# A change to a kernel

A Trainium2 kernel in Tile. Each change is traced through the code before it is run; then its result is given, and at the end why.

## The inputs

From the reference program:

~~~python
D_MODEL = 1024
BATCH = 1
SEQ = 512
DEPTH = 1
CHUNK = 64
Q_BLOCK = 128
EPS = 1e-6
D_FF = 2816
N_MOD = 9
GDN_HEADS = 4
GDN_DK = 128
GDN_DV = 128
CONV_K = 4
MLA_HEADS = 4
MLA_NOPE = 128
MLA_ROPE = 64
MLA_V = 128
MLA_Q_LORA = 384
MLA_KV_LORA = 256
ROPE_BASE = 10000.0
GDN_WIDTH = GDN_HEADS * GDN_DV
MLA_WIDTH = MLA_HEADS * MLA_V
MIX_WIDTH = GDN_WIDTH + MLA_WIDTH
IN_SPLITS = (GDN_HEADS * GDN_DK,
             GDN_HEADS * GDN_DK,
             GDN_WIDTH,
             GDN_WIDTH,
             GDN_HEADS,
             GDN_HEADS,
             MLA_Q_LORA,
             MLA_KV_LORA,
             MLA_ROPE)
N_IN = sum(IN_SPLITS)
IN_OFFSETS = tuple(int(o) for o in np.cumsum(IN_SPLITS)[:-1])
kernel_name = "hybrid_gdn_mla_macaron_adaln_block"
~~~

The reference program's inputs, by name, type and shape:

~~~text
x: float32 [1, 512, 1024]
c: float32 [1, 1024]
positions: int32 [1, 512]
w_ada: float32 [1, 1024, 9216]
b_ada: float32 [1, 9216]
ffn1_w_in: float32 [1, 1024, 5632]
ffn1_w_out: float32 [1, 2816, 1024]
w_in: float32 [1, 1024, 2760]
gdn_conv_w: float32 [1, 4, 1536]
gdn_a_log: float32 [1, 4]
gdn_dt_bias: float32 [1, 4]
gdn_norm_w: float32 [1, 128]
mla_q_norm_w: float32 [1, 384]
mla_w_uq: float32 [1, 384, 768]
mla_kv_norm_w: float32 [1, 256]
mla_w_ukv: float32 [1, 256, 1024]
qkn_q_nope: float32 [1, 128]
qkn_q_rope: float32 [1, 64]
qkn_k_nope: float32 [1, 128]
qkn_k_rope: float32 [1, 64]
mla_out_norm_w: float32 [1, 128]
w_out: float32 [1, 1024, 1024]
ffn2_w_in: float32 [1, 1024, 5632]
ffn2_w_out: float32 [1, 2816, 1024]
~~~

## The kernel

This version passes the check below. Parts that the changes do not touch are left out, as marked.

~~~python
import math
from contextlib import contextmanager
import numpy as np
import concourse.bass as bass
import concourse.tile as tile
from concourse import mybir
from concourse.masks import make_identity
from concourse._compat import with_exitstack
F32 = mybir.dt.float32
F32R = mybir.dt.float32r
I32 = mybir.dt.int32
AF = mybir.ActivationFunctionType
ALU = mybir.AluOpType
AX = mybir.AxisListType
P = 128
NT = 512
D = 1024
KT = D // P
NB = NT // P
DFF = 2816
FT = DFF // P
# ... lines 22 to 28 stand in the diff
    while gens:
        for g in list(gens):
            if next(g, "end") == "end":
                gens.remove(g)
def of(go):
    if isinstance(go, tuple):
        go[0]()
        yield
        go[1]()
    else:
        go()
class Side:
    def __init__(self, wide=1):
        self.todo, self.open, self.wide, self.at = [], [], wide, 0
    def add(self, *gens):
        self.todo.extend(gens)
    def step(self, n=1):
        for _ in range(n):
            while len(self.open) < self.wide and self.todo:
                self.open.append(self.todo.pop(0))
            if not self.open:
                return
            self.at %= len(self.open)
            if next(self.open[self.at], "end") == "end":
                self.open.pop(self.at)
            else:
                self.at += 1
    def flush(self):
        while self.open or self.todo:
            self.step()
class Rates:
    def __init__(self, sides, rates):
        self.sides, self.rates, self.at = sides, rates, 0
    def step(self, n=1):
        self.at += n
        for side, r in zip(self.sides, self.rates):
            side.step(int(self.at * r + .01) - int((self.at - n) * r + .01))
class Block:
    def __init__(self, ctx, tc, ins, out):
# ... lines 68 to 70 left out
        self.wp = ctx.enter_context(tc.tile_pool(name="wp", bufs=4))
        self.slots = ctx.enter_context(tc.tile_pool(name="slots", bufs=56))
        self.late = None
# ... lines 74 to 82 left out
    def slot(self, dt=F32, s="s", late=False):
        pool = self.slots if not (late and self.late) else self.late
        return pool.tile([P, NT], dt, tag="slot", name=self.name(s))
# ... lines 86 to 90 left out
    def acc(self):
        return self.psa.tile([P, NT], F32, tag="a", name=self.name("pa"))
    def aux(self):
        return self.psb.tile([P, NT], F32, tag="b", name=self.name("pb"))
    def load(self, dst, src):
        return self.nc.sync.dma_start(dst, src)
    @contextmanager
    def traced(self):
# ... lines 99 to 101 left out
        found += every[next(k for k in reversed(range(len(every))) if every[k] is last) + 1:]
# ... lines 103 to 115 left out
    def matmuls_in_order(self, after=None):
# ... lines 117 to 138 left out
    def rsqrt(self, v, n, y=None, t=None):
# ... lines 140 to 149 left out
        for _ in range(3):
# ... lines 151 to 154 left out
    def split_w(self, raw, hi, lo, dma=False):
        self.nc.scalar.copy(hi, raw)
        if dma:
            self.nc.scalar.activation(lo, raw, AF.Copy, scale=-1.0)
            self.nc.gpsimd.dma_start(lo.bitcast(F32), raw, accum_op=ALU.add)
            return
        self.nc.vector.tensor_tensor(out=lo, in0=raw, in1=hi.bitcast(F32), op=ALU.subtract)
    def w_tiles(self):
        t = lambda dt, tag: self.wp.tile([P, 8, P], dt, tag=tag, name=self.name(tag))
        return t(F32, "wr"), t(F32R, "wh"), t(F32R, "wl")
    def unit(self, src, kts=8, dma=False):
        raw, hi, lo = self.w_tiles()
        self.load(raw[:, :kts, :], src.rearrange("(k p) f -> p k f", p=P))
        self.split_w(raw[:, :kts, :], hi[:, :kts, :], lo[:, :kts, :], dma)
        return hi, lo
    def unit_wide(self, src, dma=False):
        raw, hi, lo = self.w_tiles()
        self.load(raw.rearrange("p (k e) f -> p k (e f)", k=4), src.rearrange("(k p) f -> p k f", p=P))
# ... lines 173 to 175 left out
    def unit_krab(self):
# ... lines 177 to 179 left out
        self.load(raw[:, :, 0:64], w[:, 2696:2760].rearrange("(k p) f -> p k f", p=P))
        self.load(raw[:, :, 64:72], w[:, 2048:2056].rearrange("(k p) f -> p k f", p=P))
        self.split_w(raw, hi, lo)
        return hi, lo
    def plan_units(self):
        ins = self.ins
        cols = lambda w, c, dma=False: self.specs.append(lambda: self.unit(w[:, c:c + P], dma=dma))
        def up(w1, f0, f1, dma=False):
            for f in range(f0, f1):
                cols(w1, f * P, dma)
                cols(w1, DFF + f * P, dma)
# ... lines 191 to 198 left out
        for r in (4, 0):
            for t in range(0, KT, 2):
# ... lines 201 to 205 left out
    def next_unit(self, ahead=1):
        self.prefetch(1 + ahead)
        return self.ready.pop(0)
    def mm3(self, out, wh, wl, xh, xl, start, stop):
        mm = self.nc.tensor.matmul
        mm(out, wh, xh, start=start, stop=False)
        mm(out, wh, xl, start=False, stop=False)
        mm(out, wl, xh, start=False, stop=stop)
    def dense(self, p, unit, xs, ts=slice(0, NT), k0=0, k1=KT, last=KT - 1, off=0):
        hi, lo = unit
# ... lines 216 to 218 left out
    def setup(self):
        nc, ins = self.nc, self.ins
        self.vecs = self.slot(s="vecs")[:, :P]
        self.load(self.vecs[72:80, :], ins["c"].rearrange("o (t p) -> (o t) p", p=P))
        self.load(self.vecs[0:72, :], ins["b_ada"].rearrange("o (t p) -> (o t) p", p=P))
        xd = ins["x"][0]
        self.xtok = [[self.slot(s="xt") for _ in range(2)] for _ in range(NB)]
        for b in range(NB):
            for j in range(2):
                self.load(self.xtok[b][j], xd[b * P:(b + 1) * P, j * NT:(j + 1) * NT])
# ... lines 229 to 235 left out
    def phase0(self, tail):
        nc = self.nc
        xall = self.const([P, KT, NT], s="xT")
        self.xT = [xall[:, t, :] for t in range(KT)]
# ... lines 240 to 243 left out
        self.sc = self.const([P, 8], s="sc")
        nc.scalar.activation(self.sc, pv[:, 72:80], AF.Silu)
# ... lines 246 to 254 left out
        tiles = [(b, j) for b in range(NB) for j in range(2)]
        for b, j in tiles:
            nc.scalar.activation(self.slot(s="jk"), self.xtok[b][j], AF.Square, accum_out=ss[:, 2 * b + j:2 * b + j + 1])
        for i in (2, 0, 1, 3):
            raw(*tiles[i])
# ... lines 260 to 262 left out
        for i in (4, 5, 6):
            raw(*tiles[i])
        unread = self.aux()
        for _ in range(2):
            nc.tensor.matmul(unread, self.ident, self.xtok[0][0], start=True, stop=True)
        self.c1, self.c2 = self.const([P, KT], s="sh"), self.const([P, KT], s="s1")
        self.new_h()
        self.new_sums(self.c1)
        self.tm = [self.slot(s="tm") for _ in range(KT)]
# ... lines 272 to 288 left out
        raw0, wh, wl = (x[:, :6, :] for x in loads[0][1])
        w = wh, wl
        nc.scalar.copy(wh, raw0)
# ... lines 292 to 297 left out
        hh, hl = self.h[0]
        nc.scalar.activation(hh, t, AF.Identity, scale=self.c2[:, 0:1], bias=self.c1[:, 0:1])
        nc.vector.tensor_scalar(out=m, in0=t, scalar1=self.c2[:, 0:1], scalar2=None, op0=ALU.mult)
        nc.vector.scalar_tensor_tensor(out=hl, in0=m, scalar=self.c1[:, 0:1], in1=hh.bitcast(F32), op0=ALU.add,
                                       op1=ALU.subtract)
# ... lines 303 to 308 stand in the diff
            if kt + 2 < KT:
                loads.append(self.phase0_load(kt + 2))
            if kt == 0:
                for j in range(6):
                    nc.tensor.matmul(pu[j], hi[:, j, :], xh, start=True, stop=False)
                rb = self.spread_diag(dg, NB)
            for j in range(6):
                if j == 0 and more:
                    cols = self.phase0_cols(kt + 1, loads[kt + 1][0])
                    if kt > 0:
                        w = weights(kt + 1)
                if j == 2 and more:
                    columns(kt + 1, *cols)
# ... lines 322 to 330 stand in the diff
                    self.mm3(pu[j], hi[:, j, :], lo[:, j, :], xh, xl, False, kt == KT - 1)
                else:
                    nc.tensor.matmul(pu[j], hi[:, j, :], xl, start=False, stop=False)
                    nc.tensor.matmul(pu[j], lo[:, j, :], xh, start=False, stop=False)
        return pu
    def phase0_load(self, kt):
        a1, win = self.ins["w_ada"][0], self.ins["ffn1_w_in"][0]
        a = self.p0.tile([P, KT, 2, P], F32, tag="ar", name=self.name("ar"))
        w = self.w_tiles()
        def ada():
            for m in range(2):
                self.load(a[:, :, m, :], a1[:, m * D + kt * P:m * D + (kt + 1) * P].rearrange("(k p) n -> p k n", p=P))
        ada()
        self.loaded = self.load(w[0][:, :6, :].rearrange("p (m j) f -> p m (j f)", m=2),
                  win[kt * P:(kt + 1) * P, :].rearrange("p (m f) -> p m f", m=2)[:, :, :384])
        return a, w
    def phase0_cols(self, kt, a):
        nc = self.nc
        pg = self.aux()
        for q in range(4):
            for e in range(2):
                kc = 2 * q + e
                nc.tensor.matmul(pg[32 * q:32 * q + 32, :256], self.sc[:, kc:kc + 1].to_broadcast([P, 32]),
                                 a[:, kc], start=(e == 0), stop=(e == 1), tile_position=(0, 32 * q))
        sg = self.slot(s="sg")[:, :256]
        nc.scalar.copy(sg, pg[:, :256])
        return sg, pg
    def new_h(self):
        self.h = [(self.slot(F32R, "hh"), self.slot(F32R, "hl")) for _ in range(KT)]
# ... lines 360 to 369 left out
    def spread_diag(self, dg, n):
# ... lines 371 to 374 left out
        nc.scalar.copy(rb[:, :n * P], pr[:, :n * P])
        return rb
    def modulate(self, kts, ts, rb, scale, shift, kept=None):
        nc = self.nc
        w = ts.stop - ts.start
        def low(kt, t):
            hh, hl = self.h[kt]
            nc.vector.scalar_tensor_tensor(out=hl[:, ts], in0=t, scalar=shift[:, kt:kt + 1],
                                           in1=hh[:, ts].bitcast(F32), op0=ALU.add, op1=ALU.subtract)
        last = None
        for kt in kts:
            t = kept[kt][:, ts] if kept else self.slot(s="hm")[:, :w]
            nc.vector.scalar_tensor_tensor(out=t, in0=self.xT[kt][:, ts], scalar=scale[:, kt:kt + 1], in1=rb[:, :w],
# ... lines 388 to 393 left out
    def square_in(self, t, ts, acc):
        nc = self.nc
        w = ts.stop - ts.start
        if t == 0:
            nc.scalar.activation(acc[:, ts], self.xT[t][:, ts], AF.Square)
# ... lines 399 to 401 left out
        eng = nc.gpsimd if w < NT and ts.start == 0 else nc.vector
        eng.tensor_tensor(out=acc[:, ts], in0=acc[:, ts], in1=sq[:, :w], op=ALU.add)
    def norm_half(self, half, acc, j, keep=False):
        ts = slice(half * HALF, half * HALF + HALF)
        dg = self.rstd_diag(self.colsum(acc[:, ts]))
        yield
        rb = self.spread_diag(dg, HALF // P)
        for k in range(0, KT, 2):
            self.modulate(range(k, k + 2), ts, rb, self.mod[j + 1], self.mod[j], self.tm if keep else None)
            yield
    def first_units(self, n, nb, lead, marks):
        units = [self.next_unit(ahead=0) for _ in range(n)]
        ps = [self.acc() for _ in range(n)]
        first = [(kt, i) for kt in range(KT) for i in range(lead)] + [(kt, i) for i in range(lead, n) for kt in range(KT)]
        mm = self.nc.tensor.matmul
        lag = 4
        def low(i, kt, ts):
            mm(ps[i][:, ts], units[i][1][:, kt, :], self.h[kt][0][:, ts], start=False, stop=kt == KT - 1)
        with self.matmuls_in_order(self.last_mm):
            ts = slice(0, HALF)
            for at, (kt, i) in enumerate(first):
                if i:
# ... lines 424 to 428 left out
                    if kt == KT - 1:
                        for k in range(KT - lag, KT):
# ... lines 431 to 433 left out
                if at in marks:
                    next(nb, None)
            drain(nb)
# ... lines 437 to 441 left out
            ts = slice(HALF, NT)
            for kt in range(KT):
# ... lines 444 to 451 left out
            nc.tensor.matmul(pc[:, b:b + 1], sq[:, b * P:(b + 1) * P], self.ones[:, 0:1], start=True, stop=True)
        return pc[:, :n]
    def rms_cols(self, v, n, width):
        nc = self.nc
# ... lines 456 to 462 stand in the diff
        tiles, accs = {}, []
        def load(i):
            if i < len(steps):
# ... lines 466 to 487 stand in the diff
        pr = self.aux()
        n = len(accs)
        for q, a in enumerate(accs):
            nc.tensor.matmul(pr[32 * q:32 * q + 32, :], self.ones[:, :32], a, start=True, stop=True,
# ... lines 492 to 499 left out
        src = pt.rearrange("p (s q) -> p s q", s=4)[:, :, 0:32 * n:32]
        bias = self.vT[:, 16 + 4 * c0:16 + 4 * c0 + 4 * n].rearrange("p (q s) -> p s q", s=4)
        nc.vector.tensor_tensor(out=col.rearrange("p (q s) -> p s q", s=4), in0=src, in1=bias, op=ALU.add)
        for h in range(n // 2):
            j = 2 + c0 // 2 + h
            part = col[:, 8 * h:8 * h + 8]
            if j in (4, 7):
                nc.vector.tensor_scalar(out=part, in0=part, scalar1=1.0, scalar2=None, op0=ALU.add)
            if j in (2, 8):
                nc.vector.tensor_scalar(out=part, in0=part, scalar1=0.5, scalar2=None, op0=ALU.mult)
            self.mod[j] = part
    def proj(self, p=None):
        u = self.next_unit()
        p = p or self.acc()
        self.dense(p, u, self.h)
        return p
    def late_enter(self, n):
        self.late_pool = self.tc.tile_pool(name="late", bufs=n)
        self.late = self.late_pool.__enter__()
    def late_exit(self):
        self.late_pool.__exit__(None, None, None)
        self.late = None
    def ffn1(self):
        self.act = []
# ... lines 524 to 532 stand in the diff
            with self.tc.tile_pool(name="p0", bufs=3) as self.p0:
# ... lines 534 to 541 stand in the diff
                nb = leave(wx)
        self.late_enter(12)
        return nb
    def raw_unit(self, w1, i):
        t = self.wp.tile([P, 8, P], F32, tag="wr", name=self.name("wr"))
        c = (i % 2) * DFF + (i // 2) * P
        self.load(t, w1[:, c:c + P].rearrange("(k p) f -> p k f", p=P))
        return t
    def unit_split(self, raws, split, i):
        hi, lo = (self.wp.tile([P, 8, P], F32R, tag=t, name=self.name(t)) for t in ("wh", "wl"))
        self.nc.scalar.copy(hi, raws[i])
        split[i] = hi, lo
        yield
        self.nc.vector.tensor_tensor(out=lo, in0=raws[i], in1=hi.bitcast(F32), op=ALU.subtract)
    def glu_steps(self, accs, f):
# ... lines 557 to 562 left out
        nc.scalar.copy(ah, a)
        self.act.append((ah, al))
        yield
        nc.vector.tensor_tensor(out=al, in0=a, in1=ah.bitcast(F32), op=ALU.subtract)
    def staggered(self, steps):
        waiting = None
        for g in steps:
            if isinstance(g, tuple):
                g[0](*g[1:])
                continue
            next(g, None)
            if waiting:
                next(waiting, None)
            waiting = g
        next(waiting, None)
    def store(self, t, blocks):
# ... lines 579 to 581 left out
        for i, b in enumerate(blocks):
            nc.tensor.transpose(p[:, i * P:(i + 1) * P], self.xT[t][:, b * P:(b + 1) * P], self.ident)
        o = self.slot(s="o")
        nc.scalar.copy(o[:, :n * P], p[:, :n * P])
        self.load(self.out[0][b0 * P:(b0 + n) * P, t * P:(t + 1) * P].rearrange("(b p) n -> p b n", p=P),
                  o[:, :n * P].rearrange("p (b n) -> p b n", b=n))
    def ffn2(self, nb):
        ins = self.ins
        w1 = ins["ffn2_w_in"][0]
        with self.tc.tile_pool(name="ws", bufs=1) as self.ws:
            ps = self.first_units(3, nb, 2, (8, 18, 15))
            with self.in_order():
                self.act = []
                self.new_sums(self.mod[6])
                leave = self.ffn_pairs(w1, ins["ffn2_w_out"][0], lambda: self.mod[8], PLAIN, {},
                                       {3: self.next_unit(ahead=0)}, dict(enumerate(ps)), self.enter2)
                leave(None)
    def new_sums(self, shift):
# ... lines 600 to 606 stand in the diff
        shift = self.shift[:, k + 4:k + 5]
        stt = v.scalar_tensor_tensor
        if which == 0:
            v.tensor_tensor(out=self.dsh[:, k:k + 1], in0=shift, in1=self.shift[:, k:k + 1], op=ALU.subtract)
            self.tv[k] = t = self.slot(s="tv")
            v.tensor_tensor(out=t[:, lo], in0=a[:, lo], in1=a[:, hi], op=ALU.subtract)
            stt(out=t[:, hi], in0=b[:, hi], scalar=shift, in1=t[:, lo], op0=ALU.add, op1=ALU.add)
            names = ("t1", "t2")
        else:
            old, t = self.tv[k], self.slot(s="tv")
# ... lines 617 to 622 stand in the diff
        nc.scalar.copy(fh, t)
        yield
        v.tensor_tensor(out=fl, in0=t, in1=fh.bitcast(F32), op=ALU.subtract)
    def pair_tasks(self, w, f, base, add):
        nc, v = self.nc, self.nc.vector
        r = {}
        flat = lambda t: t.rearrange("p k f -> p (k f)")
        A, B = slice(0, NT), slice(NT, 2 * NT)
        def tiles(names, tags, dt, bufs):
            for n, tag in zip(names, tags):
                r[n] = self.ws.tile([P, 2 * NT], dt, tag=tag, name=self.name(tag), bufs=bufs)
        def load():
            for n, c in (("g", f * P), ("u", DFF + f * P)):
                t = self.wp.tile([P, 8, P], F32, tag="wr", name=self.name("wr"))
                self.load(t, w[:, c:c + P].rearrange("(k p) f -> p k f", p=P))
                r[n] = flat(t)
        def sums():
            tiles(("x", "y"), ("sx", "sy"), F32, 1)
            v.tensor_tensor(out=r["y"][:, A], in0=r["g"][:, A], in1=r["g"][:, B], op=ALU.add)
            v.tensor_tensor(out=r["x"][:, A], in0=r["u"][:, A], in1=r["g"][:, A], op=ALU.add)
        def sums2():
            v.scalar_tensor_tensor(out=r["x"][:, B], in0=r["y"][:, A], scalar=-1.0, in1=r["u"][:, A], op0=ALU.mult,
                                   op1=ALU.subtract)
            v.tensor_tensor(out=r["y"][:, B], in0=r["u"][:, B], in1=r["x"][:, B], op=ALU.subtract)
        def hi(name, src, part=slice(0, 2 * NT)):
            def go():
                if name == "g1":
                    r["g1h"], r["g1l"] = self.slot(F32R, "gh"), self.slot(F32R, "gl")
                elif name == "y":
                    tiles(("yh", "yl"), ("yh", "yl"), F32R, 2)
                else:
                    for e in "hl":
                        r[name + e] = flat(self.wp.tile([P, 8, P], F32R, tag="w" + e, name=self.name("w" + e)))
                nc.scalar.copy(r[name + "h"], r[src][:, part])
            return go
        def lo(name, src, part=slice(0, 2 * NT)):
            def go():
                v.tensor_tensor(out=r[name + "l"], in0=r[src][:, part], in1=r[name + "h"].bitcast(F32), op=ALU.subtract)
            return go
        def early_copy(name, part):
            def go():
                if name not in r:
                    r[name] = self.slot(s=name)
                nc.scalar.copy(r[name][:, part], r["A"][:, :HALF])
            return go
        L, H = slice(0, HALF), slice(HALF, NT)
        def both():
            v.tensor_tensor(out=r["cc"], in0=r["cc"], in1=r["BC"], op=ALU.add)
        def gate0():
            v.tensor_tensor(out=r["uc"][:, H], in0=r["uc"][:, L], in1=r["BC"][:, H], op=ALU.add)
            nc.scalar.activation(r["uc"][:, H], r["uc"][:, H], AF.Silu, scale=-1.0)
        def gate1():
            nc.scalar.activation(r["cc"][:, H], r["cc"][:, H], AF.Silu, scale=-1.0)
        def act1():
            v.tensor_tensor(out=r["cc"][:, H], in0=r["cc"][:, H], in1=r["A"][:, :HALF], op=ALU.mult)
        def act0():
            v.tensor_tensor(out=r["cc"][:, L], in0=r["cc"][:, L], in1=r["uc"][:, H], op=ALU.mult)
            r["ah"] = self.slot(F32R, "ah")
            nc.scalar.copy(r["ah"], r["cc"])
        def act_low():
            al = self.slot(F32R, "al")
            v.tensor_tensor(out=al, in0=r["cc"], in1=r["ah"].bitcast(F32), op=ALU.subtract)
            self.act.append((r["ah"], al))
        r["do"] = dict(load=load, sums=sums, sums2=sums2)
        for n, src, part in (("u", "u", slice(0, 2 * NT)), ("x", "x", slice(0, 2 * NT)), ("y", "y", slice(0, 2 * NT)), ("g1", "g", B)):
            r["do"][n] = hi(n, src, part), lo(n, src, part)
        for i, (at, go) in enumerate(((-11, load), (-7, sums), (-5, sums2), (-6, hi("u", "u")), (-4, lo("u", "u")), (-4, hi("x", "x")),
                       (-3, lo("x", "x")), (-3, hi("y", "y")), (-2, lo("y", "y")), (-1, hi("g1", "g", B)),
                       (0, lo("g1", "g", B)), (1, early_copy("cc", L)), (4, early_copy("uc", L)), (7, early_copy("cc", H)),
                       (8, both), (9, gate1), (11, act1), (13, gate0), (15, act0), (16, act_low))):
            by_hand = 11 if base == 0 else 1 if base == 7 else 0
            if i >= by_hand:
                add(base + at, go)
        return r
    def product(self, r, what):
        if "A" not in r:
            r["A"], r["BC"] = self.aux(), self.aux()
        L, H = slice(0, HALF), slice(HALF, NT)
        b = lambda k0, ts: [(self.h[k][0][:, ts], self.h[k][1][:, ts]) for k in range(k0, k0 + 4)]
        out, w, part, xs, start, stop = {
            "up0": (r["A"][:, L], "u", 0, b(0, L), True, False), "up1": (r["BC"][:, L], "u", 1, b(4, L), True, True),
            "s2": (r["A"][:, L], "x", 1, self.T["t2"], False, False), "s3": (r["BC"][:, H], "x", 0, self.T["t3"], True, False),
            "s1": (r["A"][:, L], "y", 0, self.T["t1"], False, False), "s4": (r["A"][:, L], "y", 1, b(4, H), False, True),
            "gate1": (r["BC"][:, H], "g1", 0, self.T["t4"], False, True)}[what]
        mm, kw = self.nc.tensor.matmul, dict(skip_group_check=True)
        for k, (xh, xl) in enumerate(xs):
            c = slice(part * NT + k * P, part * NT + k * P + P)
            wh, wl = r[w + "h"][:, c], r[w + "l"][:, c]
            mm(out, wh, xh, start=start and k == 0, stop=False, **kw)
            mm(out, wh, xl, start=False, stop=False, **kw)
            mm(out, wl, xh, start=False, stop=stop and k == 3, **kw)
# ... lines 714 to 724 stand in the diff
        T = lambda i: self.token_sums(i % 4, i // 4)
        for i in (4, 5, 6, 7):
            raws[i] = self.raw_unit(w1, i)
        self.staggered([T(0), T(1), T(2), unit(4), glu(0), (products, 3), T(3), unit(5), (do["load"],), (products, 4), T(4),
                        glu(1), unit(6), T(5), (products, 5), of(do["sums"]), of(do["sums2"]), unit(7), (first[0],), T(6),
                        of(do["u"]), glu(2), (products, 6), of(do["x"]), (do1["load"],), T(7), of(do["y"]), of(tuple(first[1:])),
                        (products, 7), glu(3), of(do["g1"])])
    def ffn_pairs(self, w1, w2, gate, plain, raws, split, accs, enter, side=None):
        nc = self.nc
        full = slice(0, NT)
        tasks, fill = {}, {}
        add = lambda at, go: tasks.setdefault(at, []).append(go)
        n = FT - plain
        stop = 7 * (n - 1)
        pairs = [self.pair_tasks(w1, plain + j, 7 * j, add) for j in range(n)]
        def tick(to):
            for at in sorted(t for t in tasks if t <= to):
                for go in tasks.pop(at):
                    go()
        def finish(t, ts, p):
            nc.vector.scalar_tensor_tensor(out=self.xT[t][:, ts], in0=p[:, ts], scalar=gate()[:, t:t + 1],
                                           in1=self.xT[t][:, ts], op0=ALU.mult, op1=ALU.add)
        def down(k0, m, start, rate):
            r, first = {}, None
            def load(i):
                raw, hi, lo = self.w_tiles()
                self.load(raw.rearrange("p (k e) f -> p k (e f)", k=4),
                          w2[k0 * P:(k0 + m) * P, 2 * i * P:(2 * i + 2) * P].rearrange("(k p) f -> p k f", p=P))
                r[i] = raw, hi, lo
            def low(i):
                raw, hi, lo = r[i]
                nc.vector.tensor_tensor(out=lo, in0=raw, in1=hi.bitcast(F32), op=ALU.subtract)
            def k_step(t, k):
                if k == 0:
                    r["p"] = self.acc()
                half = lambda w: w.rearrange("p (k e) f -> p k e f", k=4)[:, k, t % 2, :]
                _, hi, lo = r[t // 2]
                xh, xl = self.act[k0 + k]
                self.mm3(r["p"], half(hi), half(lo), xh, xl, k == 0, k == m - 1)
                if k == m - 1:
                    p = r["p"]
                    add(at(t * m + k) + 1, lambda: finish(t, full, p))
            at = lambda i: int(start + i / rate)
            for i in range(KT // 2):
                s = at(2 * m * i)
                do = [lambda i=i: load(i), lambda i=i: nc.scalar.copy(r[i][1], r[i][0]), lambda i=i: low(i)]
                if s < 4:
                    first = do
                    continue
                for a, go in zip((8, 4, 3), do):
                    add(s - a, go)
            for t in range(KT):
                for k in range(m):
# ... lines 778 to 786 stand in the diff
                down(4 * c, 4, 28 * c + 10, 32 / 28)
            down(12, 4, 94, 1.28)
        def products(i):
            accs[i] = self.aux() if i in ((6, 7) if side else (3,)) else self.acc()
            self.dense(accs[i], split[i], self.h)
        enter(raws, split, products, lambda f: self.glu_steps(accs, f), pairs, d0, side, w1)
        k0, m = 16, 6
        units, ends = {}, {}
        def unit_load(t):
            raw = self.wp.tile([P, 8, P], F32, tag="wr", name=self.name("wr"))[:, :m, :]
            self.load(raw, w2[k0 * P:(k0 + m) * P, t * P:(t + 1) * P].rearrange("(k p) f -> p k f", p=P))
            units[t] = [raw]
        def unit_hi(t, pool=self.wp):
            units[t] += [pool.tile([P, 8, P], F32R, tag=w, name=self.name(w))[:, :m, :] for w in ("wh", "wl")]
            nc.scalar.copy(units[t][1], units[t][0])
        def unit_lo(t):
            raw, hi, lo = units[t]
            nc.vector.tensor_tensor(out=lo, in0=raw, in1=hi.bitcast(F32), op=ALU.subtract)
        def steps_of(t, a, b, ts=full):
            if t not in ends:
                ends[t] = self.aux() if t in ((3, 6, 7) if side else (3,)) else self.acc()
            self.dense(ends[t], units[t][1:], self.act[k0:], ts, a, b, m - 1)
        for t, s in enumerate((stop - 5, stop - 3, stop - 1, stop + 1)):
            add(s, lambda t=t: unit_load(t))
        for t, s in enumerate((stop, stop + 2, stop + 4, stop + 6)):
# ... lines 812 to 815 left out
        for s in range(0, stop + 13):
            tick(s)
            for j in range(n):
                if s - 7 * j in STEPS:
                    self.product(pairs[j], STEPS[s - 7 * j])
            for go in fill.pop(s, []):
                go()
# ... lines 823 to 829 stand in the diff
        for t in range(4, KT):
            unit_load(t)
        tick(stop + 13)
        steps_of(1, 4, 5)
# ... lines 834 to 839 left out
        if side:
            side.flush()
# ... lines 842 to 846 left out
        for t in range(4):
            finish(t, full, ends[t])
            if side:
# ... lines 850 to 852 left out
        def leave1(pool):
# ... lines 854 to 856 left out
            halves = [slice(0, HALF), slice(HALF, NT)]
            with self.matmuls_in_order(self.ends[mybir.EngineType.PE]):
                for half, ts in enumerate(halves):
                    for t in range(4, KT):
                        for k in (0, 3):
                            steps_of(t, k, k + 3, ts)
                            if half and (t, k) in ((5, 0), (6, 3), (7, 3)):
                                next(na, None)
# ... lines 865 to 871 left out
                drain(na)
                self.prefetch(3)
            return self.norm_half(1, accum, 3)
        def leave2(pool):
            for t in range(4, KT - 1):
# ... lines 877 to 879 left out
                if t + 2 < KT:
# ... lines 881 to 883 left out
            t = KT - 1
            ends[t] = self.acc()
            for half in range(2):
                ts = slice(half * HALF, half * HALF + HALF)
# ... lines 888 to 894 left out
        return leave1 if side else leave2
    def bc(self, col, n, w=P):
        return col.unsqueeze(2).to_broadcast([col.shape[0], n, w])
    def mixer_consts(self):
# ... lines 899 to 902 left out
        with self.tc.issue_after(self.loaded.ins):
            self.load(cw[:48, :], ins["gdn_conv_w"][0].rearrange("j (t p) -> (j t) p", p=P))
            self.load(pos_i, ins["positions"].rearrange("o (b p) -> (o b) p", p=P))
            row = 48
            self.vcol = {}
            for name, n in (("mla_q_norm_w", 3), ("mla_kv_norm_w", 2), ("gdn_norm_w", 1), ("qkn_q_nope", 1),
                            ("qkn_k_nope", 1), ("mla_out_norm_w", 1)):
                self.load(cw[row:row + n, :], ins[name].rearrange("o (t p) -> (o t) p", p=P))
# ... lines 911 to 913 left out
            for name, n in (("gdn_a_log", 4), ("gdn_dt_bias", 4), ("qkn_q_rope", 64), ("qkn_k_rope", 64)):
                self.load(vb[:, o:o + n], ins[name][0].partition_broadcast(P))
# ... lines 916 to 941 left out
        for nm, gain, sc in (("q", self.gqr, 192.0 ** -0.5), ("k", self.gkr, 1.0)):
            both = self.slot(s="rope").rearrange("p (e b c) -> p e b c", e=2, b=NB)
            c, s = both[:, 0], both[:, 1]
            for j in range(2):
                gj = gain[:, 32 * j:32 * j + 32].unsqueeze(1).to_broadcast([P, NB, 32])
                go = gain[:, 32 - 32 * j:64 - 32 * j].unsqueeze(1).to_broadcast([P, NB, 32])
                nc.vector.scalar_tensor_tensor(out=c[:, :, 32 * j:32 * j + 32], in0=cv, scalar=sc, in1=gj, op0=ALU.mult,
                                               op1=ALU.mult)
                nc.vector.scalar_tensor_tensor(out=s[:, :, 32 * j:32 * j + 32], in0=sv, scalar=sc if j else -sc, in1=go,
# ... lines 951 to 955 left out
    def masks(self):
        nc = self.nc
        tile = self.slot(s="mk")
        room = iter([tile[:, i * P:(i + 1) * P] for i in range(4)])
        g = nc.gpsimd
        self.emask = next(room)
        g.memset(self.emask, 0.0)
        g.affine_select(out=self.emask, in_=self.emask, pattern=[[1, P]], compare_op=ALU.is_ge, fill=-200.0, base=0,
                        channel_multiplier=-1)
        self.triu = next(room)
        g.affine_select(out=self.triu, in_=self.ones, pattern=[[1, P]], compare_op=ALU.is_ge, fill=0.0, base=0,
                        channel_multiplier=-1)
        wide = self.slot(s="mt")
        pair = next(room)
        for at, base, top in ((0, 0, 15), (32, -16, 31)):
            m = wide[:, 4 * at:4 * at + P]
            mv = m.rearrange("p (j i) -> p j i", i=16)
            g.affine_select(out=mv, in_=self.ones.rearrange("p (j i) -> p j i", i=16), pattern=[[-16, 8], [0, 16]],
                            compare_op=ALU.is_ge, fill=0.0, base=base, channel_multiplier=1)
            g.affine_select(out=mv, in_=mv, pattern=[[16, 8], [0, 16]], compare_op=ALU.is_ge, fill=0.0, base=top,
                            channel_multiplier=-1)
            if at:
                g.memset(mv[:, 1:8:2, :], 0.0)
            nc.vector.tensor_reduce(out=pair[:, at:at + 32], in_=m.rearrange("p (j c) -> p c j", j=4), axis=AX.X, op=ALU.add)
# ... lines 980 to 985 left out
    def sincos(self, ang):
        nc, v = self.nc, self.nc.vector
        two_pi = 2.0 * math.pi
        cs, rest = [], two_pi
# ... lines 990 to 997 left out
        for _ in range(2):
# ... lines 999 to 1045 left out
    def latents(self, nb):
# ... lines 1047 to 1052 left out
        def gather(ps):
            parts, acc = [], None
            for p in ps:
# ... lines 1056 to 1058 left out
                if acc is None:
                    acc = sq
# ... lines 1061 to 1064 left out
        qp, acc = gather(ps)
# ... lines 1066 to 1072 left out
        kp, acc = gather(ps)
# ... lines 1074 to 1076 left out
    def lifts(self, lq, wq, lkv, wkv, s):
# ... lines 1078 to 1088 left out
        drain(gates)
    def up_weight(self, name, gain, kts, width):
        nc = self.nc
        w = self.ins[name][0]
        raws = [[self.slot(s="ur") for _ in range(kts)] for _ in range(2)]
# ... lines 1094 to 1113 left out
        for kt, (wh, wl) in enumerate(ws):
# ... lines 1115 to 1199 left out
    def spread(self, rows, h):
# ... lines 1201 to 1213 left out
    def conv(self, p, ct, late=True):
# ... lines 1215 to 1217 left out
        nc.scalar.activation(a, p, AF.Copy, scale=wj(3))
# ... lines 1219 to 1244 left out
        self.kt = []
        ss = yield from self.squares(kT, self.kt)
        ve, self.kn, self.kc, self.kcd = sm("ve"), sm("kn"), sm("kc"), sm("kcd")
# ... lines 1248 to 1271 left out
        self.at = [self.slot(s="at") for _ in range(NB)]
# ... lines 1273 to 1322 left out
    def inverse(self, p):
# ... lines 1324 to 1326 left out
        at = self.at[p]
# ... lines 1328 to 1334 left out
        py = self.aux()
# ... lines 1336 to 1351 left out
        py = self.aux()
# ... lines 1353 to 1429 left out
        nc.scalar.activation(vn, pu, AF.Copy, scale=scale)
# ... lines 1431 to 1486 left out
        on = self.head_scale(self.o[p], r)
# ... lines 1488 to 1507 left out
        on = self.slot(s="on")
# ... lines 1509 to 1516 left out
        self.nc.scalar.activation(t, pt, AF.Copy, scale=gain)
        return t
    def prep_q(self, q):
        nc = self.nc
        room = self.slot(s="sq3")
# ... lines 1522 to 1550 left out
        for g in range(2):
# ... lines 1552 to 1555 left out
            nc.scalar.copy(t, pt)
            self.qrT.append(t)
        for b in range(NB):
            for g in range(2):
                for e in range(2):
                    qv, c = q[b][g][:, 192 * e:192 * e + P], 4 * b + 2 * g + e
                    nc.scalar.activation(qv, qv, AF.Copy, scale=rqn[:, c:c + 1])
# ... lines 1563 to 1567 left out
    def prep_k(self, kn):
# ... lines 1569 to 1597 left out
        for h in range(4):
            self.knT.append(self.head_tiles([kn[b][:, h * P:(h + 1) * P] for b in range(NB)], self.cwT[:, jk:jk + 1]))
            if h == 1:
# ... lines 1601 to 1604 left out
                nc.scalar.copy(self.krT, pt)
# ... lines 1606 to 1617 left out
    def attend(self, i, g, v):
# ... lines 1619 to 1622 left out
        ps = [self.aux() for _ in heads]
# ... lines 1624 to 1627 left out
        for e, p in enumerate(ps):
# ... lines 1629 to 1639 left out
        both = 2 * n <= NT
        pT = []
        for e in range(2):
            if e == 0 or not both:
                pt = self.aux()
            at = e * n if both else 0
            for b in range(i + 1):
                nc.tensor.transpose(pt[:, at + b * P:at + (b + 1) * P], pr[e][:, b * P:(b + 1) * P], self.ident)
# ... lines 1648 to 1650 left out
            nc.scalar.copy(t[:, :at + n], pt[:, :at + n])
# ... lines 1652 to 1654 left out
        for e, h in enumerate(heads):
# ... lines 1656 to 1658 left out
            if e:
                sq = self.slot(s="hn")
                nc.scalar.activation(sq[:, :2 * P], po[:, :2 * P], AF.Square)
                sums, ve = self.small(2, "as"), self.small(2, "va")
                cols = lambda x: x[:, 8 * g:8 * g + 8].rearrange("p (h b) -> p h b", h=2)[:, :, i]
                nc.vector.tensor_reduce(out=sums, in_=sq[:, :2 * P].rearrange("p (h d) -> p h d", h=2), axis=AX.X,
# ... lines 1665 to 1667 left out
                nc.vector.scalar_tensor_tensor(out=ve, in0=sums, scalar=1.0 / P, in1=ve, op0=ALU.mult, op1=ALU.add)
                self.rsqrt(ve, 2, cols(self.roots))
            nc.scalar.copy(self.ao[h][:, ts], po[:, e * P:(e + 1) * P])
            yield
        self.left[g] -= 1
        if self.left[g] == 0:
            yield
            ends = [self.attended(h, self.roots[:, 4 * h:4 * h + 4]) for h in heads]
            for _ in range(2):
                for e in ends:
                    next(e, None)
                yield
    def attended(self, h, r):
        nc = self.nc
        on = self.head_scale(self.ao[h], r)
# ... lines 1683 to 1688 left out
        mh, ml = self.mixed[4 + h] = self.slot(F32R, "mh"), self.slot(F32R, "ml")
        self.ended = nc.scalar.activation(mh, pt, AF.Copy, scale=gain).ins.name
        nc.vector.scalar_tensor_tensor(out=ml, in0=pt, scalar=gain, in1=mh.bitcast(F32), op0=ALU.mult, op1=ALU.subtract)
    def mixer(self, nb):
        nc, tc = self.nc, self.tc
# ... lines 1694 to 1700 stand in the diff
        self.al, self.roots = self.const([P, 16], s="al"), self.const([P, 16], s="roots")
        self.zT, kT, qT, vT = [], [], [], []
        def z_done(i, p):
            z = self.slot(s="z", late=True)
            nc.scalar.copy(z, p)
# ... lines 1706 to 1710 left out
        def silu(tiles):
            for t in tiles:
# ... lines 1713 to 1731 left out
        def bases():
            yield from self.base_blocks()
            inv = Side(wide=4)
            inv.add(*(self.inverse(p) for p in range(NB)))
            while inv.open or inv.todo:
                inv.step()
# ... lines 1738 to 1747 left out
        ada.flush()
        accum = self.slot(s="na")
        fill = Side()
        def others():
            while att.open or att.todo:
                att.step()
# ... lines 1754 to 1757 left out
        rest = Side(wide=3)
        rest.add(others())
        while self.inv[0] is None or deltas.open or deltas.todo:
            chain.step(2)
            deltas.step()
            rest.step(4)
            if not rest.open and not rest.todo:
                fill.step(2)
        def loosely(side, n):
            with self.traced() as block:
                side.step(n)
            self.loose.update(i.name for i in block)
        na = self.norm_half(0, accum, 6, True)
        self.mixed[:4] = [(self.slot(F32R, "mh"), self.slot(F32R, "ml")) for _ in range(4)]
        with self.matmuls_in_order():
            gated = Side(wide=NB)
            for p in range(NB):
                while self.inv[p] is None:
                    loosely(chain, 1)
                for i, _ in enumerate(self.recur(p, kT)):
                    loosely(chain, 2)
                    loosely(rest, 4)
                    if not rest.open and not rest.todo:
                        fill.step((1, 3, 2)[i])
                    gated.step()
                gated.add(self.gated_out(p))
                gated.step()
# ... lines 1785 to 1790 left out
            while rest.open or rest.todo:
                loosely(rest, 1)
            fill.step(6)
# ... lines 1794 to 1796 left out
            self.tm = [self.slot(s="tm") for _ in range(KT)]
            drain(self.out_half(1, accum, na))
            drain(na)
        return self.norm_half(1, accum, 6, True)
    def out_attended(self):
        nc = self.nc
        for t in range(KT):
            if t % 2 == 0:
                u = self.next_unit(ahead=1)
            p = self.acc()
# ... lines 1807 to 1813 left out
    def out_half(self, half, accum, na=None):
        nc = self.nc
        ts = slice(half * HALF, half * HALF + HALF)
        if half == 0:
            self.wide = []
        for t in range(KT):
            if half == 0 and t % 2 == 0:
                self.wide.append(self.next_unit(ahead=1 if t < 6 else 0))
            if half == 1 and t > 0 and t % 2 == 0:
                self.prefetch(t // 2)
            p = self.acc()
# ... lines 1825 to 1829 left out
            if na and t in (1, 2, 5):
                next(na, None)
# ... lines 1832 to 1843 left out
def kernel(**inputs):
# ... lines 1845 to 1849 left out
    for name in _INS:
        a = _np.ascontiguousarray(inputs[name])
        arrays[f"in_{name}"] = a
        ins[name] = nc.dram_tensor(f"in_{name}", a.shape, mybir.dt.from_np(a.dtype), kind="ExternalInput").ap()
# ... lines 1854 to 1858 left out
~~~

## The check

Each version is built for the chip and then run in the instruction-level simulator with its race detector on. The run must end, and the outputs must be finite and agree with the reference within bounds. A version can fail by a data race, a semaphore race, a deadlock, NaN or inf, wrong values, a read of memory that it has not written, or a refusal by the build. The simulator fills memory that was never written with NaN and refuses most reads of bytes that still belong to an earlier tile. Tile gives a tile its slot at its first write; tiles of one tag take their slots in the order in which the code first writes them, while other ready work may be reordered; a deadlock over slots is found when the kernel is built. The race detector takes semaphore waits and drains, with what follows from them, as order. Queue order serves between TensorE's matmuls and transposes, except in the row-tile case below; on another engine it does not order a compute instruction's write after an earlier compute instruction's read, whatever the distance. It also counts as data races, when nothing orders them, two engines on one PSUM bank and 32-partition quadrant, reads included; two matmuls from different row tiles of one tiling mode into one bank and quadrant; and two Pool instructions in which different Q7 cores both read or both write the same 16 partitions, the cores being counted from each operand's start partition. A wait on an engine's compute instruction covers its earlier compute instructions. Most reads of SBUF or PSUM bytes last written under another tensor's name are refused, padding included.

## Change 1, to the kernel above

~~~diff
--- before.py
+++ after.py
@@ -22,7 +22,7 @@
 EPS = 1e-6
 HALF = NT // 2
 PLAIN = 4
-FIRST = 5
+FIRST = 6
 STEPS = {0: "up0", 1: "up1", 3: "s2", 4: "s3", 6: "s1", 9: "s4", 12: "gate1"}
 def drain(*gens):
     gens = list(gens)
@@ -303,6 +303,7 @@
         nc.vector.tensor_tensor(out=wl, in0=raw0, in1=wh.bitcast(F32), op=ALU.subtract)
         raw(*tiles[7])
         pu = [self.acc() for _ in range(3)] + [self.aux() for _ in range(3)]
+        sums = []
         for kt in range(KT):
             (hi, lo), (xh, xl) = w, self.h[kt]
             more = kt + 1 < KT
@@ -322,9 +323,15 @@
                     self.modulate([kt + 1], slice(0, NT), rb, self.c2, self.c1, self.tm)
                     if kt == 0:
                         w = weights(kt + 1)
+                if j == (3 if more else 0):
+                    for _ in range(2):
+                        for x in sums:
+                            next(x, None)
+                    sums = []
                 if j == 4 and kt >= KT // 2 - 1 and more:
-                    for which in range(2):
-                        drain(self.token_sums(kt + 1 - KT // 2, which))
+                    sums = [self.token_sums(kt + 1 - KT // 2, which, True) for which in range(2)]
+                    for x in sums:
+                        next(x)
                 if j == 1 and not more:
                     tail()
                 if kt > 0:
@@ -456,7 +463,7 @@
         ve = self.small(n, "ve")
         nc.vector.tensor_scalar(out=ve, in0=v, scalar1=1.0 / width, scalar2=EPS, op0=ALU.mult, op1=ALU.add)
         return self.rsqrt(ve, n)
-    def ada(self, chunks):
+    def ada(self, chunks, spread=False, rest=4):
         nc = self.nc
         a1 = self.ins["w_ada"][0]
         steps = [(c, kc) for c in chunks for kc in range(KT)]
@@ -466,22 +473,27 @@
                 c, kc = steps[i]
                 tiles[i] = self.slot(s="ar")
                 o = 2 * D + c * NT
-                self.load(tiles[i], a1[kc * P:(kc + 1) * P, o:o + NT])
+                nc.gpsimd.dma_start(tiles[i], a1[kc * P:(kc + 1) * P, o:o + NT])
         for i in range(3):
             load(i)
+        yield
         for i, (c, kc) in enumerate(steps):
             a, sc = tiles.pop(i), self.sc[:, kc:kc + 1]
             if kc == 0:
                 acc = self.slot(s="aa")
                 accs.append(acc)
-            out = acc if kc == 0 else a
-            nc.scalar.activation(out, a, AF.Copy, scale=sc)
-            if kc:
-                nc.gpsimd.tensor_tensor(out=acc, in0=acc, in1=a, op=ALU.add)
+            if spread:
+                nc.scalar.activation(acc if kc == 0 else a, a, AF.Copy, scale=sc)
+                if kc:
+                    nc.gpsimd.tensor_tensor(out=acc, in0=acc, in1=a, op=ALU.add)
+            elif kc == 0:
+                nc.vector.tensor_scalar(out=acc, in0=a, scalar1=sc, scalar2=None, op0=ALU.mult)
+            else:
+                nc.vector.scalar_tensor_tensor(out=acc, in0=a, scalar=sc, in1=acc, op0=ALU.mult, op1=ALU.add)
             load(i + 3)
-            if i % 2:
-                yield
-        yield
+            yield
+        for _ in range(rest):
+            yield
         yield from self.ada_columns(chunks[0], accs)
     def ada_columns(self, c0, accs):
         nc = self.nc
@@ -524,9 +536,12 @@
         ins = self.ins
         w1 = ins["ffn1_w_in"][0]
         raws, split = {}, {}
+        side, self.consts = Side(), self.mixer_consts()
+        side.add(self.ada((0, 1), rest=2), self.ada((2, 3, 4, 5), True), self.ada((6, 7, 8, 9), True))
         def tail():
             for i in range(6, 10):
                 raws[i] = self.raw_unit(w1, i)
+            side.step()
             for i in (6, 7):
                 drain(self.unit_split(raws, split, i))
         with self.in_order():
@@ -534,8 +549,6 @@
                 pu = self.phase0(tail)
             accs = {i: pu[i // 2 + 3 * (i % 2)] for i in range(6)}
             with self.tc.tile_pool(name="ws", bufs=1) as self.ws:
-                side, self.consts = Side(), self.mixer_consts()
-                side.add(self.ada((0, 1, 2, 3)), self.ada((4, 5)))
                 leave = self.ffn_pairs(w1, ins["ffn1_w_out"][0], lambda: self.mod[2], FIRST, raws, split, accs, self.enter1, side)
         with self.tc.tile_pool(name="wx", bufs=2) as wx:
             with self.behind():
@@ -600,7 +613,7 @@
         self.tv, self.shift = [None] * 4, shift
         self.T = {n: [] for n in ("t1", "t2", "t3", "t4")}
         self.dsh = self.const([P, 4], s="dsh")
-    def token_sums(self, k, which):
+    def token_sums(self, k, which, late=False):
         nc, v = self.nc, self.nc.vector
         a, b = self.tm[k], self.tm[k + 4]
         lo, hi = slice(0, HALF), slice(HALF, NT)
@@ -617,6 +630,8 @@
             stt(out=t[:, lo], in0=b[:, hi], scalar=self.dsh[:, k:k + 1], in1=a[:, hi], op0=ALU.add, op1=ALU.subtract)
             stt(out=t[:, hi], in0=b[:, lo], scalar=shift, in1=old[:, hi], op0=ALU.add, op1=ALU.subtract, reverse1=True)
             names = ("t3", "t4")
+        if late:
+            yield
         fh, fl = self.slot(F32R, "fh"), self.slot(F32R, "fl")
         for name, part in zip(names, (lo, hi)):
             self.T[name].append((fh[:, part], fl[:, part]))
@@ -714,11 +729,13 @@
     def enter1(self, raws, split, products, glu, pairs, first, side, w1):
         do, do1 = pairs[0]["do"], pairs[1]["do"]
         unit = lambda i: self.unit_split(raws, split, i)
-        step = (side.step,)
-        side.step()
-        self.staggered([glu(0), step, (products, 6), unit(8), (do["load"],), glu(1), step, unit(9), (products, 7), step, glu(2),
-                        step, (do1["load"],), step, (products, 8), glu(3), step, of(do["sums"]), step, of(do["sums2"]), step,
-                        of(do["u"]), step, (products, 9), step, of(do["x"]), step, of(do["y"]), step, glu(4), of(do["g1"])])
+        step = (side.step, 3)
+        def load(i):
+            raws[i] = self.raw_unit(w1, i)
+        self.staggered([glu(0), (products, 6), unit(8), glu(1), (load, 10), unit(9), (products, 7), glu(2), (load, 11), step,
+                        unit(10), (products, 8), step, unit(11), glu(3), (do["load"],), (products, 9), step, of(do["sums"]),
+                        of(do["sums2"]), (do1["load"],), (products, 10), step, of(do["u"]), of(do["x"]), glu(4),
+                        (products, 11), step, of(do["y"]), glu(5), of(do["g1"])])
     def enter2(self, raws, split, products, glu, pairs, first, side, w1):
         do, do1 = pairs[0]["do"], pairs[1]["do"]
         unit = lambda i: self.unit_split(raws, split, i)
@@ -778,9 +795,9 @@
                     fill.setdefault(at(t * m + k), []).append(lambda t=t, k=k: k_step(t, k))
             return first
         if side:
-            d0, r = None, 128 / 103
+            d0, r = None, 128 / 96
             for c in range(4):
-                down(4 * c, 4, stop - 103 + c * 32 / r, r)
+                down(4 * c, 4, stop - 96 + c * 32 / r, r)
         else:
             d0 = down(0, 4, 1, 1.3)
             for c in (1, 2):
@@ -823,7 +840,7 @@
             if s in last:
                 steps_of(*last[s])
             if side:
-                side.step(2)
+                side.step()
                 if s in (stop, stop + 8):
                     next(self.consts)
         assert not fill
@@ -1694,7 +1711,7 @@
         lat = self.latents(nb)
         self.dp = self.ctx.enter_context(tc.tile_pool(name="dp", bufs=1, space=bass.MemoryType.DRAM))
         sides = chain, deltas, att, ada = Side(), Side(), Side(), Side()
-        ada.add(self.consts, self.ada((6, 7)), self.ada((8, 9, 10, 11)), self.ada((12, 13)))
+        ada.add(self.consts, self.ada((10, 11, 12, 13)))
         self.q = self.kv = None
         chain.add(self.lifts(*lat))
         self.ao, self.left, self.mixed = [None] * 4, [NB] * 2, [None] * 8
~~~

### Trace

1. The hunks in order.
- `FIRST = 6`: six plain pairs, so products 0..11, `n = FT - FIRST` = 16, `stop` = 7*15 = 105.
- `phase0`: `token_sums(..., True)` is split, its first part at `j == 4`, the rest at `j == 3` (or 0) of the next `kt`. Slots `tv`, `fh`, `fl`.
- `ada`: loads move to `nc.gpsimd.dma_start`, it yields after the first three loads and after every step, plus `rest` yields. There is a DVE form and a `spread` form (ACT and Pool). Tag "slot": `ar`, `aa`.
- `ffn1`: `side` is made before phase 0 with chunks (0,1), (2,3,4,5), (6,7,8,9), and one step is taken in `tail`.
- `enter1`: new order, `raws[10]`, `raws[11]`, five `step` items of 3.
- `down`: rate 128/96, start `stop - 96`. `side.step()` runs once per `s` instead of twice. The mixer keeps only (10..13).

2. Token sums. For `kt` = 3, k = 0 and `tm[0]`, `tm[4]` are read; `modulate([kt + 1], ...)` at `j == 2` has written `tm[4]`. At kt = 4, `j == 3`, two rounds of `next(x, None)` run the `fh` copy and then the `fl` subtract. The last pair starts at kt = 6 (k = 3) and is finished at kt = 7, `j == 0`. All four `k` and both `which` are complete, so `T` has its 16 tiles. Sound.

3. Weight slots ("wr", "wh", "wl", bufs=4). The order of "wr" is 6, 7, 8, 9, 10, 11, g, u, g1, u1. `(load, 10)` takes the slot of raw 6, split in `tail`; 11 takes that of 7. `do["load"]` needs 8 and 9, and both `lo` steps have run by then. `do1["load"]` needs 10 and 11, and unit 11's `lo` is issued when `glu(3)` is staggered. "wh" for unit 10 needs product 6, for 11 product 7, for `u` product 8, for `x` product 9; all are earlier in the list. No cycle.

4. PSUM. Products 6 and 7 are `aux`, 8..11 are `acc`. `glu(0..2)` precede product 8, and `glu(4)` stands before product 11. No cycle shows in the printed lines; the bufs of the two pools are left out.

5. Activations for `down`. Starts are 9, 33, 57, 81. Activation 6 + j is appended at 7j + 16: activation 7 at 23, 11 at 51, 15 at 79. Each precedes its group (33, 57, 81). Closed by `down(4 * c, 4, stop - 96 + c * 32 / r, r)`.

6. Modulation columns. Chunks (0,1) give `mod[2]`; (2..5) give `mod[3]`, `mod[4]`; (6..9) give `mod[5]`, `mod[6]`; (10..13) give `mod[7]`, `mod[8]`. The first `finish` is at s = 12. The first ada has used 16 steps before s = 0, does its last accumulation at s = 0, rests at 1 and 2 and enters its columns at s = 3. In the spread form `activation(a, a)` is in place and Pool reads SBUF only, which is legal. Values are right.

7. Does the longer life of `side` fit the 56 "slot" buffers? Standing tiles during the pairs: h 16, T 16, and plain activations 6*2 = 12, if the `glu_steps` tiles, whose lines are left out, come from `slot` as the pair path's do. That is 44, leaving 12. Per pair, relative to its base: `gh` at -1, `gl` at 0, `cc` at 1, `uc` at 4; `gh`/`gl` end with `gate1` at 12, `uc` ends at 15, where `ah` is taken; `al` at 16, then `cc` ends. Plain activation 0 is last read by k_step(7, 0) at int(9 + 28*0.75) = 30.

8. As a control, the old version: 5 plain pairs stand at 42. At s = 8, pair 0 holds 4 and pair 1 holds 3, with at most a few ada tiles; its shorter side work at two steps per `s` is over near there. At s = 29 it has 32 + 14 + about 10 = 56 with no ada. It fits.

9. The new version by hand, taking `ada_columns` to end in one step. The second ada loads at s = 4, and item i runs at s = 5 + i. It keeps three `ar` tiles, and one more `aa` each at s = 5, 13, 21, 29.
- s = 11: 44 + pair 0 (4) + pair 1 (4) + `aa` 1 + `ar` 3 = 56.
- s = 12: `gate1` of pair 0 frees two: 54. s = 13: `gh` of pair 2 and the second `aa`: 56.
- s = 14: `gl` of pair 2 wants a 57th. Item 9's ACT copy and Pool add take no new slot, so its `ar` is freed and `gl` gets it. The following `ar` load takes pair 0's `uc`, freed by `act0`.
- s = 15: `ah` of pair 0 finds 44 + 1 + 4 + 2 + 2 + 3 = 56 held.

10. Can anything still free a slot there? With ACT in program order, item 10's copy is behind `ah`. `act_low` needs `ah`. On PE, `s2` of pair 2 at s = 17 overwrites `A`, so it waits for the `cc` copy of pair 2, whose first write is behind `ah`. The `gate1` of pair 1 at s = 19 and the k_step at s = 30 stand after that on PE. Nothing is freed.

11. The body of `in_order` is left out, so suppose ACT may run the ada copies early and every `ar` slot drains. At s = 22: 44 + 2 (activation 6) + pair 1's `cc`, `ah` 2 + pair 2's 4 + pair 3's `gh`, `gl`, `cc` 3 = 55, with `aa` 3 more = 58 against 56. The `aa` tiles go only at the columns, after item 31's loads, which need slots themselves. Pair 2's `gate1` is at s = 26 on PE, behind pair 3's `s2` at s = 24, which waits for pair 3's `cc` copy. The first reader to end an activation is at s = 30. If PE also keeps its printed order, this closes into a cycle too; a few columns yields shift it by a few `s` only.

12. Remaining places. The `ar` tiles are written by a Pool-queue DMA and read under the same names; Tile orders these by semaphore. The `ada_columns` middle is left out but unchanged. No race is seen.

13. Weighing: data flow, weight slots and values hold. The fault is the slot budget: slower side work now overlaps the pairs while the sixth plain pair takes two more slots, and first writes in code order then wait on releases that stand behind them. The build's slot allocation is forecast to find a deadlock. Doubt remains over the hidden `glu_steps` tiles and `in_order`.

Verdict before the run: it deadlocks (chance of passing: 27 in 100).

### Result

The version deadlocked.

~~~text
DeadlockException: Deadlock detected!
Tile wr307_1375 (needed by I-1376, InstDMACopy from kernel.py::96) is waiting for a slot of tag 'wr' of pool 'wp' (bufs=4); all of that tag's slots are held by wr275_1181, wr276_1183, wr286_1262, wr306_1373.
Tile ah296_1313 (needed by I-1314, InstTensorCopy from kernel.py::696) is waiting for a slot of tag 'slot' of pool 'slots' (bufs=56); all of that tag's slots are held by aa257_1097, aa294_1308, ah164_693, ah171_729, ah179_768, ah196_830, ah219_929, ah227_971, al165_694, al172_730, al180_769, al197_831, al220_930, al228_972, ar283_1255, ar289_1283, ar295_1310, cc235_999, cc267_1130, fh121_500, fh123_503, fh133_560, fh135_563, fh141_613, fh143_616, fh147_637, fh149_640, fl122_501, fl124_504, fl134_561, fl136_564, fl142_614, fl144_617, fl148_638, fl150_641, gh255_1081, gh284_1259, gl256_1082, gl2 [cut]
If the tiles on a line above must be live at the same time, raise bufs= for their tag or give some of them another tag.
  line 1872, in kernel: with tile.TileContext(nc) as tc:
~~~

## Trying a fix

Step 9's count is what the message shows: of the visible names, `ah296_1313` stands before `aa257`, `aa294`, three `ar`, `cc235`, `cc267` and twelve plain activations; the list is cut. `wr307` waits behind it. Missing there: pairs alone reach 57 at s = 29, so both ada overlap and `down` must move.

~~~diff
--- before.py
+++ after.py
@@ -538,5 +538,5 @@
         raws, split = {}, {}
         side, self.consts = Side(), self.mixer_consts()
-        side.add(self.ada((0, 1), rest=2), self.ada((2, 3, 4, 5), True), self.ada((6, 7, 8, 9), True))
+        side.add(self.ada((0, 1), rest=2))
         def tail():
             for i in range(6, 10):
@@ -798,5 +798,5 @@
             d0, r = None, 128 / 96
             for c in range(4):
-                down(4 * c, 4, stop - 96 + c * 32 / r, r)
+                down(4 * c, 4, stop - 98 + c * 32 / r, r)
         else:
             d0 = down(0, 4, 1, 1.3)
@@ -841,5 +841,7 @@
                 steps_of(*last[s])
             if side:
-                side.step()
+                for c in {30: (2,), 54: (4,), 78: (6, 8)}.get(s, ()):
+                    side.add(self.ada((c, c + 1), True, 2))
+                side.step(1 if s < 30 else 3)
                 if s in (stop, stop + 8):
                     next(self.consts)
~~~

With `stop - 98`, activations 0 and 1 end at s = 28; the pairs then peak at exactly 56, at s = 23, 25, 26, 28 and 51, with no ada tile live. Two-chunk passes need five slots and start at 30, 54 and 78, where about six or more are free; the last ends near 92. Risks are the exact fit, left-out slots in `ada_columns`, the weight-tile order moved by two steps, and unseen later faults in the mixer. Chance of passing: 66 in 100.

The patched version passed the check.

The run bears out that with the ada passes moved and `down` started two steps earlier, the build no longer deadlocks; the patched version was not run on a chip. It cures the fault by lowering the live count. "both ada overlap and `down` must move" claims too much: no run had either part alone, and the 57th tile at s = 29 was counted, not shown to deadlock. Given up: most ada overlap before s = 30, and in `ffn1` the four-chunk passes and `rest=4`; the mixer's `self.ada((10, 11, 12, 13))` keeps both. The counts rest on left-out lines.

## Why change 1 failed

The deciding rule, slots given at first write in code order, stands under "The check"; bufs=56 stands in the code. A first write whose awaited releases all depend on it closes a cycle.

In the kernel before the change, `FIRST = 5` (42 standing) and `side.step(2)`, which ended the ada work early, protected the `r["ah"]` line.

On a chip. The build stops while the instructions are being ordered, so no program exists and nothing reaches a chip.

The trace in hindsight. The forecast was right. Step 9 decided it, by its total of 56 held when `ah` of pair 0 comes at s = 15.

Step 9 is false in "`aa` each at s = 5, 13, 21, 29": `aa257` is named after `gl256` (s = 6) and `aa294` just before `ah296`, so the first two come at 6 and 14. Hence "`gh` of pair 2 and the second `aa`: 56" is 55, and the 57th at s = 14 is `aa294`, not `gl`; `uc` freed by `act0` serves it. In step 10 the first ada copy behind `ah` is item 9's, not item 10's, and item 10's is behind it too; "overwrites `A`" is also wrong, because `s2` has `start` False and adds to `A`, but it waits for the `cc` copy all the same. So "The second ada loads at s = 4, and item i runs at s = 5 + i" is one step early too: it loads at s = 5 and item i runs at s = 6 + i, which points to `ada_columns` taking two steps, not the assumed one.

Steps 7 and 9 rested on left-out `glu_steps` and `ada_columns` lines; six plain `ah`/`al` pairs in the message settle the first. Step 10 assumed ACT order, `in_order` being left out; the message agrees with it, since the three `ar` tiles of items 9 to 11 are still held while `ah` waits. Step 11 was a supposition, not run. Step 12's "No race is seen" was borne out by the patched version only, since the failing one was never built.

To carry over. When a change keeps more tiles of one tag standing and stretches side work over a longer stretch, add up that tag's live tiles step by step in first-write order, and check for each waiting first write that at least one release that would give it a slot does not itself depend on that write.
